# A change to a kernel

A Trainium2 kernel in raw Bass. Each change is traced through the code before it is run; then its result is given, and at the end why.

## The inputs

From the reference program:

~~~python
D_MODEL = 1024
BATCH = 1
SEQ = 512
DEPTH = 2
CHUNK = 64
N_META = 16
BLOCK_Q = 128
EPS = 1e-6
SB_HEADS = 8
SB_HEAD_DIM = D_MODEL // 16
SB_WIDTH = SB_HEADS * SB_HEAD_DIM
CONV_CH = D_MODEL // 2
CONV_K = 3
IN_COLS = 3 * SB_WIDTH + 3 * CONV_CH
POOL_WINDOWS = (2, 4, 8, 16)
POOL_CH = D_MODEL // len(POOL_WINDOWS)
PEER_HEADS = 8
PEER_NKEYS = 128
PEER_N = PEER_NKEYS * PEER_NKEYS
PEER_TOPK = 16
PEER_HALF = 128
PEER_TOKEN_BLOCK = 128
N_EVEN = (DEPTH + 1) // 2
N_ODD = DEPTH // 2
kernel_name = 'hybrid_stickbreak_conv_pool_peer_encoder'
_drawn_inputs = setup_inputs
def setup_inputs(seed: int = 0) -> dict:
    key = jax.random.key(seed)
    ks = jax.random.split(key, 16)
    f32 = jnp.float32
    nrm = lambda k, shape, scale: jax.random.normal(k, shape, f32) * scale
    gain = lambda k, shape: 1.0 + 0.02 * jax.random.normal(k, shape, f32)
    return {
        'x': nrm(ks[0], (BATCH, SEQ, D_MODEL), 1.0),
        'meta_tokens': nrm(ks[1], (N_META, D_MODEL), 1.0),
        'even_norm_g': gain(ks[2], (N_EVEN, D_MODEL)),
        'even_w_in': nrm(ks[3], (N_EVEN, D_MODEL, IN_COLS), D_MODEL ** -0.5),
        'even_q_norm_g': gain(ks[4], (N_EVEN, SB_HEAD_DIM)),
        'even_k_norm_g': gain(ks[5], (N_EVEN, SB_HEAD_DIM)),
        'even_conv_w': nrm(ks[6], (N_EVEN, CONV_K, CONV_CH), CONV_K ** -0.5),
        'even_w_out': nrm(ks[7], (N_EVEN, SB_WIDTH + CONV_CH, D_MODEL), (SB_WIDTH + CONV_CH) ** -0.5),
        'odd_norm_g': gain(ks[8], (N_ODD, D_MODEL)),
        'odd_pool_w': nrm(ks[9], (N_ODD, len(POOL_WINDOWS), POOL_CH, POOL_CH), POOL_CH ** -0.5),
        'odd_pool_scale': gain(ks[10], (N_ODD, D_MODEL)),
        'ffn_norm_g': gain(ks[11], (DEPTH, D_MODEL)),
        'peer_w_query': nrm(ks[12], (DEPTH, D_MODEL, PEER_HEADS * 2 * PEER_HALF), D_MODEL ** -0.5),
        'peer_sub_keys': nrm(ks[13], (DEPTH, 2, PEER_HEADS, PEER_NKEYS, PEER_HALF), PEER_HALF ** -0.5),
        'peer_u': nrm(ks[14], (DEPTH, PEER_N, D_MODEL), D_MODEL ** -0.5),
        'peer_v': nrm(ks[15], (DEPTH, PEER_N, D_MODEL), PEER_HEADS ** -0.5),
    }
def setup_inputs(seed=0):
    import zlib
    import numpy as np
    out = dict(_drawn_inputs(seed))
    spreads = {}
    factors = {'even_q_norm_g': 4.287,
     'even_k_norm_g': 3.897,
     'odd_norm_g': 10.816,
     'odd_pool_scale': 10.066,
     'ffn_norm_g': 2.998}
    for name, (base, spread) in spreads.items():
        noise = np.random.default_rng([zlib.crc32(name.encode()), seed]).standard_normal(out[name].shape)
        drawn = base * np.exp(spread * noise) if base else spread * noise
        out[name] = __import__('jax').numpy.asarray(drawn.astype(out[name].dtype))
    for name, factor in factors.items():
        out[name] = (out[name] * factor).astype(out[name].dtype)
    return out
~~~

## The kernel

This version passes the check below. Parts that the changes do not touch are left out, as marked.

~~~python
import numpy as np
import concourse.bass as bass
from concourse import mybir
from contextlib import ExitStack
F32 = mybir.dt.float32
BF16 = mybir.dt.bfloat16
U32 = mybir.dt.uint32
ALU = mybir.AluOpType
ACT = mybir.ActivationFunctionType
AX = mybir.AxisListType
P = 128
D = 1024
KD = D // P
META = 16
SEQ = 512
XT = SEQ // P
TILES = XT + 1
HEADS = 8
DH = 64
# ... lines 20 to 23 left out
TOPK = 16
EXPERTS = NKEYS * NKEYS
CHUNK = 16
TILE_CHUNKS = P // CHUNK
PAIRS = TILE_CHUNKS // 2
# ... lines 29 to 31 left out
W_SLOTS = 4
LISTS = 4
WINDOWS = (2, 4, 8, 16)
PARTS = 3
# ... lines 36 to 38 left out
class Steps:
    def __init__(self, eng, sem, base=0):
        self.eng, self.sem, self.base, self.n = eng, sem, base, 0
    def did(self, ins):
        ins.then_inc(self.sem, 1)
        self.n += 1
    def settle(self):
        self.eng.wait_ge(self.sem, self.base + self.n)
# ... lines 47 to 51 left out
def rows_of(tile):
    return META if tile == XT else P
def cols_of(tile):
    return slice(SEQ, SEQ + META) if tile == XT else slice(P * tile, P * tile + P)
def program(nc, x, meta_tokens, even_norm_g, even_w_in, even_q_norm_g, even_k_norm_g, even_conv_w,
# ... lines 57 to 60 left out
    with ctx:
        def sem(name):
            return ctx.enter_context(nc.semaphore(name))
        def sb(name, shape, dt=F32, where=ctx):
            return where.enter_context(nc.sbuf_tensor(name, shape, dt))
        hres = sb("hres", [P, TILES, D])
        ident = sb("ident", [P, P])
# ... lines 68 to 72 left out
        psum = ctx.enter_context(nc.psum_tensor("psum", [P, 8, 512], F32))
        with mixer:
# ... lines 75 to 83 left out
            catT = sbm("catT", [P, KD, SEQ + META])
# ... lines 85 to 104 left out
            w_out_sb = w_ring[:, :, :, :].rearrange("p a k n -> p (a k n)").rearrange("p (k n) -> p k n", k=KD)
        wq = sb("wq", [P, KD, 2 * D])
        WQ_EARLY = 5
# ... lines 108 to 122 stand in the diff
        q_sb = sb("q_sb", [P, 512])
        q_T = sb("q_T", [P, LISTS, P])
        work = sb("work", [P, 512])
        cand = sb("cand", [P, 512])
        sv = sb("sv", [P, LISTS, TOPK])
        si = sb("si", [P, LISTS, TOPK], U32)
        sif = sb("sif", [P, LISTS, TOPK])
        tv = sb("tv", [P, 2, TOPK])
        tpos = sb("tpos", [P, 2, TOPK], U32)
        ta = sb("ta", [P, 2, TOPK], U32)
# ... lines 133 to 135 left out
        iota16 = sb("iota16", [P, TOPK])
# ... lines 137 to 139 left out
        soft_sum = sb("soft_sum", [P, HEADS])
        soft_r = sb("soft_r", [P, HEADS])
# ... lines 142 to 146 left out
        weight = [sb(f"weight{i}", [P, CHUNK]) for i in range(2)]
        ga = sb("ga", [P, CHUNK])
        gb_ = sb("gb", [P, CHUNK])
# ... lines 150 to 156 stand in the diff
        y_ps = psum[:, 4:6, :]
        FA, FB = psum[:, 6, :], psum[:, 7, :]
        s_x = [sem(f"x_loaded{t}") for t in range(TILES)]
        s_small = sem("small_loaded")
        s_win = [sem(f"w_in_loaded{i}") for i in range(2)]
# ... lines 162 to 167 stand in the diff
        s_rstd = sem("rstd_ready")
        s_xn = sem("xn_ready")
        s_xnT = sem("xn_transposed")
# ... lines 171 to 179 left out
        s_conv = sem("conv_done")
# ... lines 181 to 189 left out
        s_av = sem("head_attended")
        s_att = sem("head_copied")
        s_proj = sem("out_projected")
        s_mix = sem("mixer_added")
        s_wq = sem("w_query_loaded")
        s_keys_raw = sem("keys_loaded")
        s_keys_ps = sem("keys_transposed")
        s_keys = sem("keys_copied")
        s_ffng = sem("ffn_gain_loaded")
        s_oddw = sem("odd_weights_loaded")
        s_hsq = sem("h_squares_step")
# ... lines 201 to 247 left out
        Z_AT = {3: (0, 0), 2: (0, P), 1: (1, 0), 0: (2, 0), XT: (3, 0)}
        Z_META = (1, 384)
        SEGMENTS = [(slice(0, 1), 0, 384), (slice(1, 2), 0, 400), (slice(2, 4), 0, 512)]
        def z_cols(t, b):
            bank, at = Z_AT[b]
# ... lines 253 to 259 left out
        def newton(dve, steps, guess, total, n, result, last):
            w = guess.shape[-1]
            a, b = nt_a[0:guess.shape[0], 0:w], nt_b[0:guess.shape[0], 0:w]
            steps.did(nc.vector.tensor_scalar(a, total, 1.0 / n, EPS, ALU.mult, ALU.add))
            steps.did(nc.vector.tensor_tensor(b, guess, guess, ALU.mult))
            steps.settle()
            steps.did(nc.vector.tensor_tensor(b, b, a, ALU.mult))
            steps.settle()
# ... lines 268 to 273 stand in the diff
            sp_.dma_start(hres[0:META, XT, :], meta_tokens[:, :]).then_inc(s_x[XT], 16)
            w_in = even_w_in[0].rearrange("(k p) n -> p k n", p=P)
            for g in range(6):
                if g >= 2:
                    if g - 2 < 3:
                        sp_.wait_ge(s_qkv_ps, TILES * (g - 1))
# ... lines 280 to 292 left out
            sp_.dma_start(w_out_sb, even_w_out[0].rearrange("(k p) n -> p k n", p=P)).then_inc(s_wout, 16)
        SMALL = 6 * 16
        def wq_sync(sp_, layer, k0, k1):
            if layer == 0:
                if k0 == 0:
                    sp_.wait_ge(s_fm_ps, 12)
                    sp_.wait_ge(s_conv, 8)
                    sp_.wait_ge(s_ssqk, TILES)
                else:
                    sp_.wait_ge(s_qk_in, 2 * HEADS)
                    sp_.wait_ge(s_v_in, HEADS)
            elif k0 == 0:
                sp_.wait_ge(s_q_ps, PAIRS * 5)
# ... lines 306 to 327 stand in the diff
                sp_.dma_start(pool_w[:, g, :, :], odd_pool_w[0, g].rearrange("(k p) n -> p k n", p=P)).then_inc(s_oddw, 16)
        ODD_LOADS = 6 * 16
        def save_parts(sp_, job, chunk, n_tokens):
            sp_.wait_ge(s_parts, job + 1)
            n = n_tokens // CHUNK
            for i in range(PARTS):
                sp_.dma_start(parts_dram[bass.ds(chunk, n), i, :, :], part[i][0:n_tokens, :]).then_inc(s_saved, 16)
            sp_.wait_ge(s_saved, 16 * PARTS * (job + 1))
            apart(sp_)
        def fetch_parts(sp_, u, par):
            wait(sp_, s_dot, CHUNK * (u - 1))
            sp_.dma_start(hparts[:, par, :], parts_dram[bass.ds(u, 1), :, :, :].rearrange("u a t d -> (u a t) d")).then_inc(s_fetched[par], 16)
        def mixer_constants(pool):
# ... lines 341 to 356 left out
            c.did(nc.gpsimd.affine_select(out=ident[:, :], in_=ident[:, :], compare_op=ALU.not_equal, fill=1.0,
                                          base=0, pattern=[[-1, P]], channel_multiplier=1))
            c.did(nc.gpsimd.affine_select(out=causal[:, :], in_=causal[:, :], compare_op=ALU.is_gt, fill=0.0,
                                          base=0, pattern=[[1, P]], channel_multiplier=-1))
            c.did(nc.gpsimd.affine_select(out=neg[:, :], in_=neg[:, :], compare_op=ALU.is_gt, fill=-BIG,
                                          base=0, pattern=[[1, P]], channel_multiplier=-1))
            c.did(nc.gpsimd.affine_select(out=neg_tri[:, :], in_=neg_tri[:, :], compare_op=ALU.is_ge, fill=0.0,
                                          base=0, pattern=[[-1, P]], channel_multiplier=1))
            c.did(nc.gpsimd.affine_select(out=neg_rest[:, :], in_=neg_rest[:, :], compare_op=ALU.is_gt, fill=0.0,
                                          base=0, pattern=[[1, P]], channel_multiplier=-1))
            c.did(nc.gpsimd.affine_select(out=ident_b[:, :], in_=ident_b[:, :], compare_op=ALU.not_equal, fill=1.0,
                                          base=0, pattern=[[-1, P]], channel_multiplier=1))
# ... lines 369 to 383 stand in the diff
            c.settle()
            c.did(nc.gpsimd.affine_select(out=strip[:, :], in_=strip[:, :], compare_op=ALU.not_equal, fill=1.0,
                                          base=-(P - 1), pattern=[[1, 2 * P - 1]], channel_multiplier=0))
            for g, w in enumerate(WINDOWS):
                c.did(nc.gpsimd.affine_select(out=band[:, g, :], in_=band[:, g, :], compare_op=ALU.is_ge, fill=0.0,
                                              base=0, pattern=[[1, P]], channel_multiplier=-1))
                c.did(nc.gpsimd.affine_select(out=band_prev[:, g, :], in_=band_prev[:, g, :], compare_op=ALU.is_ge,
                                              fill=0.0, base=w - 1 - P, pattern=[[-1, P]], channel_multiplier=1))
            for i in range(PARTS):
                c.settle()
                c.did(nc.gpsimd.affine_select(out=pick[:, :, :], in_=pick[:, :, :], compare_op=ALU.not_equal, fill=1.0,
                                              base=-CHUNK * i, pattern=[[-1, CHUNK], [0, P]], channel_multiplier=1))
            c.settle()
            for g, w in enumerate(WINDOWS):
                c.did(nc.gpsimd.affine_select(out=band[:, g, :], in_=band[:, g, :], compare_op=ALU.is_ge, fill=0.0,
                                              base=w - 1, pattern=[[-1, P]], channel_multiplier=1))
            c.settle()
# ... lines 401 to 407 stand in the diff
                n = rows_of(t)
                pe.wait_ge(s_xn, i + 1)
                if i >= 2:
                    pe.wait_ge(s_hT, 2 * (i - 1))
                for k in range(KD):
                    last = nc.tensor.transpose(psum[:, 2 * (i % 2) + k // 4, n * (k % 4):n * (k % 4) + n],
                                               xn[0:n, i % 2, P * k:P * k + P], ident[0:n, 0:n])
                last.then_inc(s_xnT, 1)
            pe.wait_ge(s_hT, 2 * TILES)
            for g in range(3):
                pe.wait_ge(s_win[g % 2], 16 * (g // 2 + 1))
                for t in range(TILES):
# ... lines 420 to 423 left out
                    for k in range(KD):
                        last = nc.tensor.matmul(psum[0:n, 4 + i % 4, :], hT[:, k, cols_of(t)], w_ring[:, g % 2, k, :],
                                                start=(k == 0), stop=(k == KD - 1))
                    last.then_inc(s_qkv_ps, 1)
            pe.wait_ge(s_qkv, 3 * TILES)
            for g in range(3):
                pe.wait_ge(s_win[(g + 3) % 2], 16 * ((g + 3) // 2 + 1))
                for m in range(4):
# ... lines 432 to 437 left out
                    for k in range(KD):
                        w = w_ring[:, (g + 3) % 2, k, P * m:P * m + P]
                        nc.tensor.matmul(psum[:, 4 + 2 * (i % 2), :], w, hT[:, k, 0:SEQ], start=(k == 0), stop=(k == KD - 1))
                        last = nc.tensor.matmul(psum[:, 5 + 2 * (i % 2), 0:META], w, hT[:, k, SEQ:SEQ + META],
                                                start=(k == 0), stop=(k == KD - 1))
                    last.then_inc(s_fm_ps, 1)
            pe.wait_ge(s_fm_u, 8)
            def transpose_qk(h, par):
# ... lines 446 to 448 left out
                for i, src in enumerate((qs[par], ks[par])):
                    for t in range(TILES):
                        n = rows_of(t)
                        bank = 4 * par + 2 * i + t // XT
                        at = P * (t % XT)
                        last = nc.tensor.transpose(psum[0:DH, bank, at:at + n], src[0:n, t, :], ident[0:n, 0:n])
                last.then_inc(s_qkT_ps, 1)
            def scores(h, par):
                pe.wait_ge(s_qkT, 4 * h + 4)
                for b in KEY_BLOCKS + [XT]:
                    bank, at = Z_AT[b]
# ... lines 460 to 465 left out
            def add(bank, cols, lhsT, rhs):
                return nc.tensor.matmul(psum[:, bank, cols], lhsT, rhs, start=False, stop=True, skip_group_check=True)
            def subtract_later(h, par, segment):
                pe.wait_ge(s_sp, 3 * h + segment + 1)
                for b in ((3, 2), (1,), (0,))[segment]:
                    bank, at = Z_AT[b]
# ... lines 472 to 476 left out
                    last = add(bank, slice(at, at + P), ident_b[:, :], neg[:, :])
                if segment == 1:
                    bank, cols = 4 * par + Z_META[0], slice(Z_META[1], Z_META[1] + META)
                    add(bank, cols, neg_tri[0:META, :], sp[par][0:META, Z_META[0], cols])
                    last = add(bank, cols, ident_b[:, :], neg[:, 0:META])
                if segment == 2:
                    add(4 * par + 3, slice(0, SEQ), neg_tri[0:META, :], sp[par][0:META, 3, :])
                    last = add(4 * par + 3, slice(0, SEQ), neg_ones[:, :], z_cols(sp[par], 0))
                last.then_inc(s_S, 1)
            def attend(h, par):
                pe.wait_ge(s_v_in, h + 1)
                for segment, blocks in enumerate(((3, 2), (1,), (0, XT))):
                    pe.wait_ge(s_w, 3 * h + segment + 1)
                    for b in blocks:
                        q0, rows = (0, META) if b == XT else (P * b, P)
                        last = nc.tensor.matmul(psum[0:DH, 4 * par, q0:SEQ], vs[par][0:rows, b, :],
# ... lines 493 to 506 left out
            with pe.Fori(0, HEADS // 2 - 1) as pair:
                head(2 * pair, 0)
                head(2 * pair + 1, 1)
            head(HEADS - 2, 0)
            head(HEADS - 1, 1, more=False)
# ... lines 512 to 528 stand in the diff
            a = Steps(act, s_act)
            for t in range(TILES):
                n = rows_of(t)
                act.wait_ge(s_x[t], 16)
                a.did(nc.scalar.activation(sp[t % 2][0:n, 0:2, :].rearrange("p a b -> p (a b)"),
                                           hres[0:n, t, :], ACT.Square, accum_out=ss[0:n, t:t + 1]))
                a.settle()
            a.did(nc.scalar.activation(rstd[:, :], ss[:, :], ACT.Ln, scale=1.0 / D, bias=eps_col[:, :]))
            a.settle()
            nc.scalar.activation(rstd[:, :], rstd[:, :], ACT.Exp, scale=-0.5).then_inc(s_ss, 1)
            for g in range(3):
                for t in range(TILES):
# ... lines 541 to 543 left out
                    nc.scalar.copy(qkv[0:n, t, g, :], psum[0:n, 4 + i % 4, :]).then_inc(s_qkv, 1)
            for i in range(8):
                act.wait_ge(s_fm_ps, i + 1)
                dst = gate_b[:, i, :] if i < 4 else conv_in[:, i - 4, 2:2 + META + SEQ]
                nc.scalar.copy(dst[:, META:META + SEQ], psum[:, 4 + 2 * (i % 2), :]).then_inc(s_fm_a, 1)
                nc.scalar.copy(dst[:, 0:META], psum[:, 5 + 2 * (i % 2), 0:META]).then_inc(s_fm_a, 1)
            act.wait_ge(s_ssqk, TILES)
# ... lines 551 to 553 left out
            def take_v(h, par):
                if not (isinstance(h, int) and h < 2):
                    act.wait_ge(s_av, h - 1)
                nc.scalar.copy(vs[par][:, :, :], qkv[:, :, 2, bass.ts(h, DH)]).then_inc(s_v_in, 1)
            def copy_qk(h, par):
                act.wait_ge(s_qkT_ps, h + 1)
                for i, (dst, gain) in enumerate(((qT[par], qg8), (kT[par], kg))):
                    bank = 4 * par + 2 * i
                    nc.scalar.activation(dst[:, 0:SEQ], psum[0:DH, bank, :], ACT.Copy, scale=gain[:, 0:1]).then_inc(s_qkT, 1)
# ... lines 563 to 566 left out
            def log_terms(h, par, first, end):
                if first == 0:
                    act.wait_ge(s_z, h + 1)
                for func, segment, after in LOG_STEPS[first:end]:
                    banks, c0, c1 = SEGMENTS[segment]
                    dst = sp[par][:, banks, c0:c1]
# ... lines 573 to 584 left out
            def copy_out(h, par, block):
                act.wait_ge(s_av, h + 1)
                rows = slice(DH * par, DH * par + DH)
                nc.scalar.copy(catT[rows, block, 0:SEQ], psum[0:DH, 4 * par, :]).then_inc(s_att, 1)
                nc.scalar.copy(catT[rows, block, SEQ:SEQ + META], psum[0:DH, 4 * par + 1, 0:META]).then_inc(s_att, 1)
# ... lines 590 to 613 left out
        def mixer_vector(dve):
# ... lines 615 to 620 left out
            for t in range(TILES):
# ... lines 622 to 625 left out
                nc.vector.tensor_scalar(xn[0:n, t % 2, :], hres[0:n, t, :], rstd[0:n, t:t + 1], None, ALU.mult).then_inc(s_xn, 1)
# ... lines 627 to 633 left out
            dve.wait_ge(s_xnT, TILES)
            for t in range(TILES):
                n = rows_of(t)
                dve.wait_ge(s_qkv, TILES + t + 1)
# ... lines 638 to 642 left out
                nc.vector.tensor_reduce(ssqk[0:n, t, :], xn[0:n, t % 2, :].rearrange("p (h c) -> p h c", c=DH), AX.X,
                                        ALU.add).then_inc(s_ssqk, 1)
# ... lines 645 to 647 left out
            for m in range(4):
# ... lines 649 to 654 left out
                if m:
                    dve.wait_ge(s_conv, 2 * m)
# ... lines 657 to 663 left out
                nc.vector.tensor_tensor(catT[:, 4 + m, 0:SEQ], conv_y[:, META:n], gate_b[:, m, META:n], ALU.mult).then_inc(s_conv, 1)
                nc.vector.tensor_tensor(catT[:, 4 + m, SEQ:SEQ + META], conv_y[:, 0:META], gate_b[:, m, 0:META],
                                        ALU.mult).then_inc(s_conv, 1)
# ... lines 667 to 669 left out
            def scale_qk(h, par):
                if not (isinstance(h, int) and h < 2):
                    dve.wait_ge(s_qkT_ps, h - 1)
                for i, dst in enumerate((qs[par], ks[par])):
                    scale = rqk[:, :, bass.ds(h + HEADS * i, 1)].to_broadcast([P, TILES, DH])
                    nc.vector.tensor_tensor(dst[:, :, :], qkv[:, :, i, bass.ts(h, DH)], scale, ALU.mult).then_inc(s_qk_in, 1)
            def softplus(h, par):
                s = Steps(dve, s_dve, before + HEAD_STEPS * h)
                for segment, logs in enumerate((6, 8, 9)):
# ... lines 679 to 698 left out
                    nc.vector.tensor_tensor(v, v, z_cols(sp[par], b + 1), ALU.add).then_inc(s_sp, 1)
# ... lines 700 to 702 left out
            with dve.Fori(0, HEADS // 2 - 1) as pair:
                for hh in range(2):
                    softplus(2 * pair + hh, hh)
# ... lines 706 to 718 stand in the diff
            if layer and not half:
# ... lines 720 to 726 stand in the diff
            act.wait_ge(s_keys_ps, 2 * layer + half + 1)
            for p_ in range(2):
                nc.scalar.copy(lists[:, p_, 4 * half:4 * half + 4, :],
                               (FA, FB)[p_].rearrange("p (h k) -> p h k", h=4)).then_inc(s_keys, 1)
        def norm_scalar(act, job, n, src):
            wait(act, s_parts, job)
            wait(act, s_saved, 16 * PARTS * job)
# ... lines 734 to 736 left out
            nc.scalar.activation(rstd[0:n, 0:1], ss[0:n, 0:1], ACT.Ln, scale=1.0 / D, bias=eps_col[0:n, :]).then_inc(s_hsq, 1)
            act.wait_ge(s_hsq, 2 * job + 2)
            nc.scalar.activation(rstd[0:n, 0:1], rstd[0:n, 0:1], ACT.Exp, scale=-0.5).then_inc(s_hguess, 1)
        def transposed_scalar(act, job, n):
            act.wait_ge(s_hbT_ps, job + 1)
            for half in range(2):
                nc.scalar.copy(hbT[:, 4 * half:4 * half + 4, 0:n],
                               (FA, FB)[half][:, 0:4 * n].rearrange("p (k n) -> p k n", k=4)).then_inc(s_hbT, 1)
        def norm_vector(dve, job, n, src, layer):
            dve.wait_ge(s_hguess, job + 1)
# ... lines 747 to 752 stand in the diff
        def split_vector(dve, job, n, step):
            if step == 1:
# ... lines 755 to 757 left out
            if step % 2 == 0:
                nc.vector.tensor_copy(part[step // 2][0:n, :], hb[0:n, :]).then_inc(s_split if step < SPLIT else s_parts, 1)
            else:
                nc.vector.tensor_tensor(hb[0:n, :], hb[0:n, :], part[step // 2][0:n, :], ALU.subtract).then_inc(s_split, 1)
        def start_tensor(pe, job, n, layer):
            pe.wait_ge(s_hb, job + 1)
            pe.wait_ge(s_keys, 4 * (layer + 1))
            pe.wait_ge(s_wq, 16 * KD * (layer + 1))
            pe.wait_ge(s_routed, PAIRS * job + 1)
            wait(pe, s_idx, job)
            wait(pe, s_hbT, 2 * job)
            wait(pe, s_qT, PAIRS * job)
            for k in range(KD):
                last = nc.tensor.transpose((FA, FB)[k // 4][:, n * (k % 4):n * (k % 4) + n], hb[0:n, P * k:P * k + P],
                                           ident[0:n, 0:n])
            last.then_inc(s_hbT_ps, 1)
# ... lines 774 to 779 left out
        def query_scalar(act, piece, n, src):
            act.wait_ge(s_q_ps, piece + 1)
            nc.scalar.copy(q_sb[0:n, :], src[0:n, :]).then_inc(s_q, 1)
        def queryT_tensor(pe, piece, n):
            pe.wait_ge(s_q, piece + 1)
            apart(pe)
            for i in range(LISTS):
                last = nc.tensor.transpose(FB[:, n * i:n * i + n], q_sb[0:n, P * i:P * i + P], ident[0:n, 0:n])
            last.then_inc(s_qT_ps, 1)
        def queryT_scalar(act, piece, n):
            act.wait_ge(s_qT_ps, piece + 1)
            nc.scalar.copy(q_T[:, :, 0:n], FB[:, 0:LISTS * n].rearrange("p (a n) -> p a n", a=LISTS)).then_inc(s_qT, 1)
        def free_tensor(pe, piece):
            wait(pe, s_read, piece)
        def scores_tensor(pe, piece, s, n):
            pe.wait_ge(s_qT, piece + 1)
            for i in range(LISTS):
                lists = keysT[:, bass.ds(LISTS * s + i, 1), :].rearrange("p a k -> p (a k)")
                last = nc.tensor.matmul(FA[0:n, P * i:P * i + P], q_T[:, i, 0:n], lists, start=True, stop=True)
            last.then_inc(s_sc, 1)
# ... lines 800 to 802 left out
        def topk_stages(dve, piece, s, n):
# ... lines 804 to 838 left out
            def lists_best():
                dve.wait_ge(s_sc, piece + 1)
# ... lines 841 to 938 left out
        def pool_diff_tensor(pe, k, job):
# ... lines 940 to 946 left out
            for c in range(KD):
                dst = (FA, FB)[c // 4][:, P * (c % 4):P * (c % 4) + P]
                nc.tensor.matmul(dst, hb[:, P * c:P * c + P], band[:, c // 2, :], start=True, stop=False)
                last = nc.tensor.matmul(dst, prev[:, P * c:P * c + P], band_prev[:, c // 2, :], start=False, stop=True)
            last.then_inc(s_dT_ps, 1)
        def pool_mix_tensor(pe, k):
            pe.wait_ge(s_dT, 2 * k)
            for g in range(4):
                for c in range(2):
                    last = nc.tensor.matmul((FA, FB)[g // 2][:, 256 * (g % 2):256 * (g % 2) + 256], hbT[:, 2 * g + c, :],
# ... lines 957 to 1018 left out
        def open_sum(pe, tiles):
            wait(pe, s_yadd, tiles)
            pe.wait_ge(s_setup, SETUP_STEPS)
# ... lines 1022 to 1027 left out
        def stage_u(act, u, par):
            wait(act, s_dot, CHUNK * (u - 1))
            apart(act)
            nc.scalar.copy(idx_u[par][:, :], idxT[:, bass.ds(CHUNK * u, CHUNK)]).then_inc(s_idx_u, 1)
        def stage_v(act, v, par):
            wait(act, s_acc, CHUNK * (v - 1))
            apart(act)
            nc.scalar.copy(idx_v[par][:, :], idxT[:, bass.ds(CHUNK * v, CHUNK)]).then_inc(s_idx_v, 1)
# ... lines 1036 to 1039 left out
        def columns_scalar(act, v, par, pos, hooks=()):
            act.wait_ge(s_weight, v + 1)
            for i in range(CHUNK):
                wait(act, s_acc, CHUNK * v + i + 1 - W_SLOTS)
# ... lines 1044 to 1080 left out
        def take_sum(dve, tiles, dst, n):
            dve.wait_ge(s_y, tiles + 1)
            nc.vector.tensor_tensor(dst, dst, y_ps[0:n, :, :].rearrange("p a b -> p (a b)"), ALU.add).then_inc(s_yadd, 1)
# ... lines 1084 to 1092 stand in the diff
                def step():
                    if k == 0:
                        pe.wait_ge(s_read, p0 + e)
                        pe.wait_ge(s_hbT, 2 * job + 2)
                    query_tensor(pe, p0 + e, 2 * s + e, P, k, k + 2, FA)
# ... lines 1098 to 1116 left out
        def start_stages_tensor(pe, job, k):
            layer = 0 if k is None else 1
# ... lines 1119 to 1138 left out
        def _(sp_):
            mixer_sync(sp_)
            wq_sync(sp_, 0, 0, WQ_EARLY)
# ... lines 1142 to 1149 stand in the diff
            save_parts(sp_, 2, 1 + TILE_CHUNKS, P)
            meta_prev_sync(sp_)
            def chunk_of(j, s):
# ... lines 1153 to 1156 left out
            def save(j):
                save_parts(sp_, j + 3, TILE_CHUNKS * (j + 2) + 1, P)
            with sp_.Fori(0, 2) as j:
# ... lines 1160 to 1178 left out
            with sp_.Fori(0, PAIRS) as s:
                pair(LAST - 1, s)
            with sp_.Fori(0, PAIRS - 2) as s:
# ... lines 1182 to 1184 left out
            sp_.dma_start(out[0].rearrange("(t p) d -> p t d", p=P), hres[:, 0:XT, :]).then_inc(s_out, 16)
            sp_.wait_ge(s_out, 16)
        @block.gpsimd
        def _(pool):
# ... lines 1189 to 1194 stand in the diff
            def pair(j, s):
                u = TILE_CHUNKS * j + 3 + 2 * s
                gather_pool(pool, u, u - 2, 1)
                gather_pool(pool, u + 1, u - 1, 0)
            with pool.Fori(0, LAST) as j:
                with pool.Fori(0, PAIRS) as s:
                    pair(j, s)
            with pool.Fori(0, PAIRS - 1) as s:
                pair(LAST, s)
            gather_pool(pool, None, CHUNKS - 2, 1)
            gather_pool(pool, None, CHUNKS - 1, 0)
# ... lines 1206 to 1215 stand in the diff
                    query_scalar(act, PAIRS * job + s, n, QUERY_BANK)
                    queryT_scalar(act, PAIRS * job + s, n)
                tail_scalar(act, job, n)
# ... lines 1219 to 1229 left out
            def iteration(j, start=(), keys=()):
                with act.Fori(0, 2) as s:
# ... lines 1232 to 1235 left out
            route(0, META, META_ROWS)
            route(1, P, tile_of(0))
# ... lines 1238 to 1243 stand in the diff
            transposed_scalar(act, 2, P)
            gelu_scalar(act, 0)
# ... lines 1246 to 1248 left out
            act.wait_ge(s_setup, SETUP_STEPS)
            columns_scalar(act, 0, 0, 0)
            pool_norm_scalar(act, 0, 3, META, META_ROWS)
            with act.Fori(0, 2) as j:
                iteration(j, start_stages_scalar(act, j + 3, None, tile_of(j + 2)))
            iteration(2, start_stages_scalar(act, 5, 1, tile_of(0)),
                      [(4, lambda: keys_scalar(act, 1, 0)), (11, lambda: keys_scalar(act, 1, 1))])
            with act.Fori(3, 6) as j:
                iteration(j, start_stages_scalar(act, j + 3, j - 1, tile_of(j - 2)))
            iteration(LAST - 1)
            with act.Fori(0, PAIRS - 2) as s:
                pair(LAST, s)
            pair(LAST, PAIRS - 2, stage_last=False)
            stage_v(act, CHUNKS - 1, 0)
            gelu_scalar(act, CHUNKS - 1)
            columns_scalar(act, CHUNKS - 2, 1, 2 * CHUNK * (PAIRS - 1))
            columns_scalar(act, CHUNKS - 1, 0, 2 * CHUNK * (PAIRS - 1) + CHUNK)
# ... lines 1266 to 1273 stand in the diff
                norm_vector(dve, job, n, src, 0)
                for i in range(SPLIT + 1):
                    split_vector(dve, job, n, i)
# ... lines 1277 to 1282 stand in the diff
            def pair(j, s, first=(), second=()):
                u = TILE_CHUNKS * j + 3 + 2 * s
                dots_vector(dve, u, 1, first)
                dots_vector(dve, u + 1, 0, second)
            def iteration(j, layer, start=()):
                job = j + 2
                with dve.Fori(0, 2) as s:
                    pair(j, s, *routing_vector(dve, job, s))
                pair(j, 2, [(0, lambda: logits_vector(dve, job, P)), (2, lambda: gates_vector(dve, job, P)),
                            (4, lambda: tables_vector(dve, job, P, META + P * (j + 1), layer))])
# ... lines 1293 to 1302 left out
            with dve.Fori(0, 2) as j:
                iteration(j, 0, start_stages_vector(dve, j + 3, None, tile_of(j + 2)))
            iteration(2, 0, start_stages_vector(dve, 5, 1, tile_of(0)))
            with dve.Fori(3, 6) as j:
                iteration(j, 1, start_stages_vector(dve, j + 3, j - 1, tile_of(j - 2)))
            iteration(LAST - 1, 1)
            with dve.Fori(0, PAIRS - 1) as s:
                pair(LAST, s)
            gelu_weights(dve, CHUNKS - 1, 0)
            take_sum(dve, LAST + 1, tile_of(XT - 1), P)
# ... lines 1313 to 1319 stand in the diff
                start_tensor(pe, job, n, 0)
                pe.wait_ge(s_hbT, 2 * job + 2)
                query_tensor(pe, PAIRS * job, 0, n, 0, KD, QUERY_BANK)
                def piece(s, more):
                    queryT_tensor(pe, PAIRS * job + s, n)
                    if not (job == 0 and isinstance(s, int) and s == 0):
                        pe.wait_ge(s_read, PAIRS * job + s)
# ... lines 1327 to 1336 stand in the diff
                fetched = PAIRS * j + 1 + s
                experts_tensor(pe, u, u - 2, 1, fetched + 1, first)
                experts_tensor(pe, u + 1, u - 1, 0, fetched + 2, second)
            def iteration(j, start=(), keys=()):
                open_sum(pe, j + 1)
                with pe.Fori(0, 2) as s:
                    pair(j, s, *routing_tensor(pe, j + 2, s))
# ... lines 1344 to 1352 stand in the diff
            open_sum(pe, 0)
            experts_tensor(pe, 2, 0, 0, 2)
            close_sum(pe)
            with pe.Fori(0, 2) as j:
# ... lines 1357 to 1359 left out
            with pe.Fori(3, 6) as j:
# ... lines 1361 to 1383 left out
~~~

## The check

Each version is built for the chip and then run in the instruction-level simulator with its race detector on. The run must end, and the outputs must be finite and agree with the reference within bounds. A version can fail by a data race, a semaphore race, a deadlock, NaN or inf, wrong values, a read of memory that it has not written, or a refusal by the build. The simulator fills memory that was never written with NaN and refuses most reads of bytes that still belong to an earlier tile.

## Change 1, to the kernel above

~~~diff
--- before.py
+++ after.py
@@ -108,15 +108,16 @@
         keysT = sb("keysT", [P, 2 * HEADS, NKEYS])
         u_ring = sb("u_ring", [P, U_SLOTS, D])
         v_ring = sb("v_ring", [P, V_SLOTS, D])
+        hparts = sb("hparts", [PARTS * CHUNK, 2, D], BF16)
+        odd_g = sb("odd_g", [P, D])
+        pool_s = sb("pool_s", [P, D])
+        w_col = sb("w_col", [P, W_SLOTS, P])
+        pool_w = sb("pool_w", [P, 4, 2, 256])
         hb = sb("hb", [P, D])
         hbT = sb("hbT", [P, KD, P])
         part = [sb(f"part{i}", [P, D], BF16) for i in range(PARTS)]
-        hparts = sb("hparts", [PARTS * CHUNK, 2, D], BF16)
         pick = sb("pick", [PARTS * CHUNK, CHUNK, P], BF16)
         ffn_g = sb("ffn_g", [P, D])
-        odd_g = sb("odd_g", [P, D])
-        pool_s = sb("pool_s", [P, D])
-        pool_w = sb("pool_w", [P, 4, 2, 256])
         prev = sb("prev", [P, D])
         band = sb("band", [P, 4, P])
         band_prev = sb("band_prev", [P, 4, P])
@@ -150,7 +151,6 @@
         ge = sb("ge", [P, CHUNK])
         gx = sb("gx", [P, CHUNK])
         strip = sb("strip", [P, 2 * P - 1])
-        w_col = sb("w_col", [P, W_SLOTS, P])
         zeros = sb("zeros", [P, 512], BF16)
         parts_dram = nc.dram_tensor("parts_dram", [CHUNKS, PARTS, CHUNK, D], BF16, kind="Internal").ap()
         bc = [psum[:, 0:2, :], psum[:, 2:4, :]]
@@ -162,6 +162,7 @@
         s_wout = sem("w_out_loaded")
         s_const = sem("mixer_constants_step")
         s_setup = sem("expert_constants_step")
+        s_iota = sem("place_numbers_ready")
         s_act = sem("act_step")
         s_dve = sem("dve_step")
         s_ss = sem("squares_summed")
@@ -268,6 +269,7 @@
             steps.did(nc.vector.tensor_scalar(b, b, -0.5, 1.5, ALU.mult, ALU.add))
             steps.settle()
             nc.vector.tensor_tensor(result, guess, b, ALU.mult).then_inc(last, 1)
+        META_ROWS = hres[0:META, XT, :]
         def mixer_sync(sp_):
             for t in range(XT):
                 sp_.dma_start(hres[:, t, :], x[0, P * t:P * t + P, :]).then_inc(s_x[t], 16)
@@ -306,22 +308,25 @@
             w = peer_w_query[layer].rearrange("(k p) n -> p k n", p=P)
             for k in range(k0, k1):
                 sp_.dma_start(wq[:, k, :], w[:, k, :]).then_inc(s_wq, 16)
+        def raw_keys(layer, half):
+            return hb[:, :].rearrange("p (a c) -> p a c", a=KD) if (layer, half) == (0, 1) else hbT
         def keys_sync(sp_, layer, half):
             if half == 0:
                 if layer == 0:
-                    sp_.wait_ge(s_mix, 2 * TILES)
-                    sp_.wait_ge(s_proj, 2 * TILES)
+                    sp_.wait_ge(s_att, 2 * HEADS)
+                    sp_.wait_ge(s_conv, 8)
                 else:
                     sp_.wait_ge(s_q_ps, PAIRS * 5)
                     sp_.wait_ge(s_hb, 5)
                 sp_.dma_start(ffn_g[:, :], ffn_norm_g[layer:layer + 1, :].broadcast_to([P, D])).then_inc(s_ffng, 16)
-            else:
+            elif layer:
                 sp_.wait_ge(s_keys_ps, 2 * layer + 1)
             for p_ in range(2):
-                sp_.dma_start(hbT[:, 4 * p_:4 * p_ + 4, :],
+                sp_.dma_start(raw_keys(layer, half)[:, 4 * p_:4 * p_ + 4, :],
                               peer_sub_keys[layer, p_, 4 * half:4 * half + 4, :, :].rearrange("h k c -> k h c")
                               ).then_inc(s_keys_raw, 16)
         def odd_weights_sync(sp_):
+            sp_.wait_ge(s_proj, 2 * TILES)
             sp_.dma_start(odd_g[:, :], odd_norm_g[0:1, :].broadcast_to([P, D])).then_inc(s_oddw, 16)
             sp_.dma_start(pool_s[:, :], odd_pool_scale[0:1, :].broadcast_to([P, D])).then_inc(s_oddw, 16)
             for g in range(4):
@@ -369,15 +374,15 @@
             return c.n
         MIXER_CONSTANTS = 20
         def expert_constants(pool):
-            pool.wait_ge(s_mix, 2 * TILES)
-            pool.wait_ge(s_proj, 2 * TILES)
+            pool.wait_ge(s_att, 2 * HEADS)
+            pool.wait_ge(s_conv, 8)
+            nc.gpsimd.iota(iota16[:, :], pattern=[[1, TOPK]], base=0, channel_multiplier=0,
+                           allow_small_or_imprecise_dtypes=True).then_inc(s_iota, 1)
             c = Steps(pool, s_setup)
             c.did(nc.gpsimd.memset(pick[:, :, :], 0.0))
             c.did(nc.gpsimd.memset(strip[:, :], 0.0))
             c.did(nc.gpsimd.memset(zeros[:, :], 0.0))
             c.did(nc.gpsimd.memset(prev[:, :], 0.0))
-            c.did(nc.gpsimd.iota(iota16[:, :], pattern=[[1, TOPK]], base=0, channel_multiplier=0,
-                                 allow_small_or_imprecise_dtypes=True))
             for g, w in enumerate(WINDOWS):
                 c.did(nc.gpsimd.memset(band[:, g, :], 1.0 / w))
                 c.did(nc.gpsimd.memset(band_prev[:, g, :], 1.0 / w))
@@ -401,7 +406,7 @@
             for g in range(4):
                 c.did(nc.gpsimd.tensor_tensor(band[:, g, :], band[:, g, :], ident[:, :], ALU.subtract))
             assert c.n == SETUP_STEPS, c.n
-        SETUP_STEPS = 5 + 8 + 1 + 8 + PARTS + 4 + 4
+        SETUP_STEPS = 4 + 8 + 1 + 8 + PARTS + 4 + 4
         def mixer_tensor(pe):
             pe.wait_ge(s_const, MIXER_CONSTANTS)
             for i, t in enumerate(range(TILES)):
@@ -512,17 +517,24 @@
             pe.wait_ge(s_att, 2 * HEADS)
             pe.wait_ge(s_conv, 8)
             pe.wait_ge(s_wout, 16)
-            for t in range(TILES):
-                n = rows_of(t)
-                for half in range(2):
-                    i = 2 * t + half
-                    if i >= 4:
-                        pe.wait_ge(s_mix, i - 3)
-                    for k in range(KD):
-                        last = nc.tensor.matmul(psum[0:n, i % 4, :], catT[:, k, cols_of(t)],
-                                                w_out_sb[:, k, 512 * half:512 * half + 512],
-                                                start=(k == 0), stop=(k == KD - 1))
-                    last.then_inc(s_proj, 1)
+            project_tensor(pe, 0)
+        PROJECTED = [XT] + list(range(XT))
+        def project_tensor(pe, place):
+            t = PROJECTED[place]
+            for half in range(2):
+                i = 2 * place + half
+                if i >= 4:
+                    pe.wait_ge(s_mix, i - 3)
+                for k in range(KD):
+                    last = nc.tensor.matmul(psum[0:rows_of(t), i % 4, :], catT[:, k, cols_of(t)],
+                                            w_out_sb[:, k, 512 * half:512 * half + 512], start=(k == 0), stop=(k == KD - 1))
+                last.then_inc(s_proj, 1)
+        def add_projected(dve, place, dst, n):
+            for half in range(2):
+                dve.wait_ge(s_proj, 2 * place + half + 1)
+                bank = psum[0:n, bass.ds((2 * place + half) % 4, 1), :].rearrange("p a b -> p (a b)")
+                v = dst[:, 512 * half:512 * half + 512]
+                nc.vector.tensor_tensor(v, v, bank, ALU.add).then_inc(s_mix, 1)
         def mixer_scalar(act):
             nc.scalar.preload_act_table_set("natural_log_exp_and_others")
             act.wait_ge(s_const, MIXER_CONSTANTS)
@@ -706,13 +718,7 @@
                     scale_qk(2 * pair + hh + 2, hh)
             softplus(HEADS - 2, 0)
             softplus(HEADS - 1, 1)
-            for t in range(TILES):
-                n = rows_of(t)
-                for half in range(2):
-                    i = 2 * t + half
-                    dve.wait_ge(s_proj, i + 1)
-                    v = hres[0:n, t, 512 * half:512 * half + 512]
-                    nc.vector.tensor_tensor(v, v, psum[0:n, i % 4, :], ALU.add).then_inc(s_mix, 1)
+            add_projected(dve, 0, META_ROWS, META)
         def keys_tensor(pe, layer, half):
             pe.wait_ge(s_keys_raw, 32 * (2 * layer + half + 1))
             wait(pe, s_keys, 2 * (2 * layer + half))
@@ -720,7 +726,8 @@
                 pe.wait_ge(s_routed, PAIRS * 5 + 1)
                 pe.wait_ge(s_idx, 5)
             for i in range(8):
-                last = nc.tensor.transpose((FA, FB)[i // 4][:, P * (i % 4):P * (i % 4) + P], hbT[:, i, :], ident[:, :])
+                last = nc.tensor.transpose((FA, FB)[i // 4][:, P * (i % 4):P * (i % 4) + P],
+                                           raw_keys(layer, half)[:, i, :], ident[:, :])
             last.then_inc(s_keys_ps, 1)
         def keys_scalar(act, layer, half):
             lists = keysT[:, :, :].rearrange("c (h a) k -> c a h k", a=2)
@@ -747,6 +754,7 @@
             newton(dve, Steps(dve, s_hnewton, (NEWTON + 1) * job), rstd[0:n, 0:1], ss[0:n, 0:1], D, rstd[0:n, 0:1], s_hnewton)
             dve.wait_ge(s_hnewton, (NEWTON + 1) * (job + 1))
             dve.wait_ge(s_ffng, 16 * (layer + 1))
+            dve.wait_ge(s_keys_ps, 2)
             nc.vector.scalar_tensor_tensor(out=hb[0:n, :], in0=src, scalar=rstd[0:n, 0:1], in1=ffn_g[0:n, :],
                                            op0=ALU.mult, op1=ALU.mult).then_inc(s_hb, 1)
             dve.wait_ge(s_hb, job + 1)
@@ -1084,9 +1092,8 @@
             dve.wait_ge(s_yadd, tiles + 1)
         def tile_of(slot, n=P):
             return hres[0:n, bass.ds(slot, 1), :].rearrange("p a d -> p (a d)")
-        META_ROWS = hres[0:META, XT, :]
         LAST = 2 * XT - 1
-        QUERY_BANK = psum[:, 0, :]
+        QUERY_BANK = psum[:, 4, :]
         def routing_tensor(pe, job, s):
             p0 = PAIRS * job + 2 * s
             def query(e, k):
@@ -1142,8 +1149,8 @@
             wq_sync(sp_, 0, WQ_EARLY, KD)
             keys_sync(sp_, 0, 0)
             keys_sync(sp_, 0, 1)
+            save_parts(sp_, 0, 0, META)
             odd_weights_sync(sp_)
-            save_parts(sp_, 0, 0, META)
             save_parts(sp_, 1, 1, P)
             for u in range(4):
                 fetch_parts(sp_, u, u % 2)
@@ -1189,6 +1196,7 @@
             n = mixer_constants(pool)
             assert n == MIXER_CONSTANTS
             expert_constants(pool)
+            pool.wait_ge(s_proj, 2 * TILES)
             gather_pool(pool, 0, None, 0)
             gather_pool(pool, 1, None, 1)
             gather_pool(pool, 2, 0, 0)
@@ -1206,10 +1214,10 @@
         @block.scalar
         def _(act):
             mixer_scalar(act)
-            act.wait_ge(s_mix, 2 * TILES)
             keys_scalar(act, 0, 0)
             keys_scalar(act, 0, 1)
             def route(job, n, src):
+                act.wait_ge(s_mix, 2 * (job + 1))
                 norm_scalar(act, job, n, src)
                 transposed_scalar(act, job, n)
                 with act.Fori(0, PAIRS) as s:
@@ -1238,6 +1246,7 @@
             act.wait_ge(s_idx, 2)
             stage_u(act, 0, 0)
             stage_u(act, 1, 1)
+            act.wait_ge(s_mix, 2 * TILES)
             norm_scalar(act, 2, P, tile_of(1))
             stage_u(act, 2, 0)
             stage_v(act, 0, 0)
@@ -1266,8 +1275,7 @@
         @block.vector
         def _(dve):
             mixer_vector(dve)
-            dve.wait_ge(s_mix, 2 * TILES)
-            dve.wait_ge(s_setup, SETUP_STEPS)
+            dve.wait_ge(s_iota, 1)
             nc.vector.memset(tv[:, :, :], 0.0).then_inc(s_routed, 1)
             dve.wait_ge(s_routed, 1)
             def route(job, n, src, col):
@@ -1277,6 +1285,8 @@
                 with dve.Fori(0, PAIRS) as s:
                     for stage in topk_stages(dve, PAIRS * job + s, s, n):
                         stage()
+                    if job == 0:
+                        add_projected(dve, s + 1, tile_of(s), P)
                 logits_vector(dve, job, n)
                 gates_vector(dve, job, n)
                 tables_vector(dve, job, n, col, 0)
@@ -1313,7 +1323,6 @@
         @block.tensor
         def _(pe):
             mixer_tensor(pe)
-            pe.wait_ge(s_mix, 2 * TILES)
             keys_tensor(pe, 0, 0)
             keys_tensor(pe, 0, 1)
             def route(job, n):
@@ -1327,10 +1336,15 @@
                     scores_tensor(pe, PAIRS * job + s, s, n)
                     if more:
                         query_tensor(pe, PAIRS * job + s + 1, s + 1, n, 0, KD, QUERY_BANK)
-                piece(0, True)
-                with pe.Fori(1, PAIRS - 1) as s:
-                    piece(s, True)
-                piece(PAIRS - 1, False)
+                if job == 0:
+                    for s in range(PAIRS):
+                        piece(s, s + 1 < PAIRS)
+                        project_tensor(pe, s + 1)
+                else:
+                    piece(0, True)
+                    with pe.Fori(1, PAIRS - 1) as s:
+                        piece(s, True)
+                    piece(PAIRS - 1, False)
                 tail_tensor(pe, job, n)
             def pair(j, s, first=(), second=()):
                 u = TILE_CHUNKS * j + 3 + 2 * s
@@ -1344,9 +1358,10 @@
                 pair(j, 2, [(3, lambda: tail_tensor(pe, j + 2, P))], keys)
                 pair(j, 3, start)
                 close_sum(pe)
-            pe.wait_ge(s_setup, SETUP_STEPS)
             route(0, META)
             route(1, P)
+            pe.wait_ge(s_setup, SETUP_STEPS)
+            pe.wait_ge(s_mix, 2 * TILES)
             experts_tensor(pe, 0, None, 0, 1)
             start_tensor(pe, 2, P, 0)
             experts_tensor(pe, 1, None, 1, 1)
~~~

### Trace

1. Hunks in order.
   - Allocation: `hparts`, `odd_g`, `pool_s`, `w_col` and `pool_w` move ahead of `hb`. No shape changes.
   - New semaphore `s_iota`. `META_ROWS` is defined earlier with the same slice.
   - New `raw_keys`: half (0,1) uses `hb`, every other half `hbT`. `keys_sync` for layer 0 starts on `s_att`/`s_conv`, and its second half loses the `s_keys_ps` wait.
   - `odd_weights_sync` gains `s_proj >= 10`.
   - `expert_constants` starts on `s_att`/`s_conv`. The iota goes onto `s_iota`, and SETUP_STEPS has 4 in place of 5.
   - Projection is split into `project_tensor`/`add_projected` with the meta tile first. PSUM banks 0 to 3, `s_proj`, `s_mix`.
   - `keys_tensor` reads `raw_keys`. `norm_vector` waits `s_keys_ps >= 2` before writing `hb`.
   - QUERY_BANK moves from bank 0 to bank 4.
   - SP order: `save_parts(0)` precedes `odd_weights_sync`. Pool waits `s_proj` before gathers.
   - Scalar, vector and tensor lose the global `s_mix`/`s_setup` waits. Smaller ones are added, and route 0 interleaves projection pieces.

2. Allocation. The moved buffers keep their shapes, so the total does not grow. They lie in a region that the `with mixer:` block had used, so the question is who writes them while `catT` or `w_ring` is still read. The DMAs to `odd_g`, `pool_s` and `pool_w` follow `sp_.wait_ge(s_proj, 2 * TILES)`. `fetch_parts` into `hparts` is later on the same SP stream. `u_ring`/`v_ring` gathers follow the Pool wait on `s_proj`. `w_col` is written by `columns_scalar` after `act.wait_ge(s_mix, 2 * TILES)`, and `s_mix` 10 implies `s_proj` 10. The exact overlap of `hb`, `hbT` and `keysT` with mixer buffers depends on omitted lines 75 to 104, so no finding rests on it.

3. Iota and constants. `iota16` is written once by Pool and increments `s_iota`. DVE waits `s_iota >= 1` before routing. The count drops from 5 to 4 because one `c.did` left, so the assert still matches. `zeros` is guarded in `open_sum` by `s_setup`, and `columns_scalar` follows `act.wait_ge(s_setup, SETUP_STEPS)`. These close. Whether `meta_prev_sync` keeps an order with the memset of `prev` lies in left-out lines.

4. Projection counts. Place 0 is tile XT: i = 0, 1 in banks 0, 1; `s_proj` becomes 2 and DVE makes `s_mix` 2. In route 0 on PE, s = 0 projects place 1 (i = 2, 3, no wait). s = 1 gives i = 4, 5 and waits `s_mix` 1, 2, already met. s = 2 gives i = 6, 7 and waits 3, 4, which DVE gives after the top-k of s = 0. s = 3 gives i = 8, 9 and waits 5, 6, given after the top-k of s = 1. PE issues scores of piece s before each projection, so DVE can reach each point. The final value is 10 and nothing cycles. `tile_of(s)` matches `PROJECTED[s + 1] = s`.

5. The dynamic bank is `bass.ds((2 * place + half) % 4, 1)` with `place = s + 1` from `Fori`. Values for s = 0..3 are banks 2,3 / 0,1 / 2,3 / 0,1, the same as PE's. The bank read is a legal VectorE operand with one PSUM input. Whether the builder lowers `%` on a loop value is not shown; it stays a small doubt.

6. QUERY_BANK. Bank 0 would now collide with projection of later tiles; bank 4 does not. Bank 4 was last used by the last head (par 1), whose copies give `s_att` 16, awaited by PE before projecting. `y_ps` also includes bank 4, but `open_sum(pe, 0)` comes later on PE, after route 1; the query copies of route 1 precede its `queryT_tensor` through `s_q`. This closes.

7. Mixer sum ordering. `route(job)` on Act waits `s_mix >= 2 * (job + 1)`: job 0 needs 2 (meta), job 1 needs 4 (tile 0). DVE's own read of `hres` follows `s_hguess`, which Act raises after that wait. Job 2 follows `s_mix` 10. No stale read appears.

8. `hb` as raw-key store. The DMA into `hb` must be read by transposes before DVE overwrites it. `dve.wait_ge(s_keys_ps, 2)` precedes the first `hb` write, and the second transposition makes `s_keys_ps` 2. `hbT` is rewritten by Act only after `s_hbT_ps`, later on PE than both key transpositions. `keys_tensor(0, 1)` waits `s_keys` 2 before reusing banks 6 and 7. The overwrite side closes.

9. The arrival side. SP now runs `keys_sync(sp_, 0, 0)` and `keys_sync(sp_, 0, 1)` back to back. The old wait `sp_.wait_ge(s_keys_ps, 2 * layer + 1)` sits under `elif layer:`, so for layer 0 it is gone. Four DMAs are issued with no wait between them, each `.then_inc(s_keys_raw, 16)`: two into `hbT`, two into `hb`. The total is 64.

10. PE in `keys_tensor(pe, 0, 0)` waits `pe.wait_ge(s_keys_raw, 32 * (2 * layer + half + 1))`, that is 32, then transposes all eight blocks of `hbT`. Does 32 mean that the two `hbT` DMAs have landed? The Trainium skill, on DMA, says the 16 increments come from engines finishing independently, that completion is not FIFO per issuing engine, and that two DMAs in flight on one semaphore can satisfy an intermediate threshold before the first has landed. It asks for one semaphore per in-flight slot. For example 16 increments from the first, 10 from the second and 6 from the third make 32 with part of `hbT` still unwritten.

11. Could another wait cover it? `s_ffng` is a different semaphore and is not awaited by PE here. `wait(pe, s_keys, 0)` says nothing of loads. `s_wq` is awaited later, in `start_tensor`. Nothing before the first transpose orders the `hbT` DMAs. In the old code only 32 increments could exist at that point, because half 1 waited for `s_keys_ps >= 1`. The wait for 64 in half 1 is sound, since it is the full sum. For layer 1 the guard remains, and no layer-0 load is then open.

12. Other places with shared DMA semaphores: `s_wq` is awaited at 16 * KD, the full sum, and `save_parts` waits for its full sum before the next group. `fetch_parts` alternates `s_fetched[par]` and waits on `s_dot` before each reuse. The new `s_keys_raw` use is the only intermediate threshold found with later increments already outstanding.

13. Weighing. Slot and step counts, the projection handshake, bank 4 and the late buffers hold as printed; the modulo in a loop and the hidden layout remain doubts. The fault met first is `s_keys_raw >= 32` with 64 increments in flight: the wait can be met by different increments, present on every schedule as an unordered wait. Its consequence is also an unordered read of `hbT`, but the semaphore itself is the cause. The forecast is a semaphore race at the first `keys_tensor`.

Verdict before the run: it fails with a semaphore race (chance of passing: 8 in 100).

### Result

The version failed with a semaphore race.

~~~text
SemaphoreRace: PE (I-11826) waits for semaphore $142 keys_loaded >= 32, which can be met by SP (I-91) (incremented it to 16), SP (I-92) (incremented it to 32) and also by SP (I-93) (incremented it to 48), SP (I-94) (incremented it to 64): on hardware the wait may pass after either.
~~~

## Trying a fix

Step 10 found it. PE's `keys_loaded >= 32` expects SP I-91 and I-92, the `hbT` loads; I-93 and I-94, the `hb` loads, can supply counts too. One semaphore per half separates them and keeps the early second load, which restoring the removed wait would delay.

~~~diff
--- before.py
+++ after.py
@@ -194,5 +194,5 @@
         s_mix = sem("mixer_added")
         s_wq = sem("w_query_loaded")
-        s_keys_raw = sem("keys_loaded")
+        s_keys_raw = [sem(f"keys_loaded{i}") for i in range(2)]
         s_keys_ps = sem("keys_transposed")
         s_keys = sem("keys_copied")
@@ -325,5 +325,5 @@
                 sp_.dma_start(raw_keys(layer, half)[:, 4 * p_:4 * p_ + 4, :],
                               peer_sub_keys[layer, p_, 4 * half:4 * half + 4, :, :].rearrange("h k c -> k h c")
-                              ).then_inc(s_keys_raw, 16)
+                              ).then_inc(s_keys_raw[half], 16)
         def odd_weights_sync(sp_):
             sp_.wait_ge(s_proj, 2 * TILES)
@@ -721,5 +721,5 @@
             add_projected(dve, 0, META_ROWS, META)
         def keys_tensor(pe, layer, half):
-            pe.wait_ge(s_keys_raw, 32 * (2 * layer + half + 1))
+            pe.wait_ge(s_keys_raw[half], 32 * (layer + 1))
             wait(pe, s_keys, 2 * (2 * layer + half))
             if layer and not half:
~~~

Each half now waits for its own two DMAs: 32 in layer 0 and 64 in layer 1. Layer 1's loads follow PE's layer 0 waits through `s_q_ps` and `s_keys_ps`, so neither threshold gains an early increment. One semaphore is added and no buffer. The remaining risks are a use of `s_keys_raw` in a left-out line, the dynamic bank index, and an overlap of early writes with mixer buffers that the first message hid. Chance of passing: 76 in 100.

The patched version passed the check.

The pass confirms that one semaphore per half cures the race, with no order added between the halves. Both early loads and the whole change stay. It gives up one more semaphore. The same race could be mended in `keys_sync` by a wait for the first half's 32 before the second half's loads, at the price of their overlap. The moved buffers and the moved query bank passed only as part of the whole, and the patched version was not run on a chip.

## Why change 1 failed

A wait for at least a count is safe against an increment ordered after the wait, or after the increments that it counts. Before the change, SP's wait on `s_keys_ps` put the second half's loads after PE's wait. The Trainium skill's DMA page gives the reason for the rule: engines finish independently, so a shared count can pass early. A chip could then transpose an `hbT` not fully loaded; that was not run.

The trace in hindsight. The forecast was right, and for the right cause. Steps 9 and 10 decided it, and they hold; so does step 13's reading that the wait itself is at fault.

Step 2 left the overlap of `hb`, `hbT` and `keysT` with mixer buffers to left-out lines, and step 3 did the same for `meta_prev_sync`. Step 5's doubt about `%` on a loop value is settled: the failing version was built and simulated, and the patched version keeps that line. The patched version also keeps the layout and passes, so the simulator accepts it; that settles nothing for the chip. The run of the patched version showed no second fault.

To carry over. When a change removes a wait between two groups of DMAs that increment one semaphore, check whether the first group's threshold can now be met by the second group's increments; if so, give each group in flight its own semaphore, or order the second group's increments after the wait on the first group's threshold, or after the first group's increments.
